# Transformer block: two feed-forwards, gated linear attention, indexed top-k attention

A Trainium2 kernel in Tile, and a series of changes to it. Each change is traced through the code, then its result is given.

The block runs a feed-forward, a mixer that joins gated linear attention with top-k softmax attention, and a second feed-forward; most matmul operands are split into a high and a low part. The mixer's weight units stream through six `whi` and six `wlo` slots, filled in index order by `need`, and their projections accumulate in the two `pj` slots of `ps_pj`. In the mixer, the generator `fill` (the rest of `gla_items(1)`, then `dq_steps`) is stepped between the steps of `side`, which is `gla(1)`; `side` is stepped once before `gla_items(1)` sets `g_in[1]`, so that first step reads nothing from it. `in_order` chains the TensorE instructions of that stretch in code order. When `side` is drained, its two last `po` tiles also take `pj` slots, and its `og` tiles share the tags `og0` and `og1` with the `part` tiles of `stage_split`.

## The inputs

The reference program's inputs, by name, type and shape:

~~~text
x: float32 [1, 1024, 1024]
w_in: float32 [1, 1024, 3672]
w_gla_a2: float32 [1, 16, 256]
b_gla_a: float32 [1, 256]
gla_norm_g: float32 [1, 128]
w_out: float32 [1, 1024, 1024]
ffn1_w_gu: float32 [1, 1024, 5632]
ffn1_w_down: float32 [1, 2816, 1024]
ffn2_w_gu: float32 [1, 1024, 5632]
ffn2_w_down: float32 [1, 2816, 1024]
ln1_g: float32 [1, 1024]
ln1_b: float32 [1, 1024]
ln2_g: float32 [1, 1024]
ln2_b: float32 [1, 1024]
ln3_g: float32 [1, 1024]
ln3_b: float32 [1, 1024]
~~~

## The kernel

This version passes the check below. Parts that the changes do not touch are left out, as marked.

~~~python
from contextlib import ExitStack, contextmanager
import concourse.bass as bass
import concourse.tile as tile
from concourse import mybir
from concourse.masks import make_identity
F32 = mybir.dt.float32
F32R = mybir.dt.float32r
BF16 = mybir.dt.bfloat16
F16 = mybir.dt.float16
I32 = mybir.dt.int32
U8 = mybir.dt.uint8
AF = mybir.ActivationFunctionType
ALU = mybir.AluOpType
PSUM = bass.MemoryType.PSUM
DRAM = bass.MemoryType.DRAM
P = 128
T = 1024
D = 1024
KD = D // P
FF = 2816
NF = FF // P
NB = T // P
HT = T // 2
HP = P // 2
TOPK = 256
ALPHA = 2.0**0.25
LN_EPS = 1e-5
RMS_EPS = 1e-6
NEG = -3.0e38
DROP = -1.0e30
RING = 6
C_GQ, C_GK, C_GV, C_GG, C_GA = 0, 256, 512, 1024, 1536
C_DQ, C_DK, C_DV, C_IQ, C_IK, C_END = 1552, 2064, 2576, 3088, 3600, 3672
R_IW, R_GA = 64, 96
class Weights:
# ... lines 36 to 43 left out
    def add(self, view, loads, clear=False):
        self.descs.append((view, loads, clear))
        return len(self.descs) - 1
    def need(self, first, last, ring=RING):
        top = min(first + ring - 1, len(self.descs) - 1)
        assert last <= top
        while len(self.made) <= top:
            self._make(len(self.made))
# ... lines 52 to 67 left out
    def get(self, i):
        return self.made[i]
    def raw(self, name):
        self.turn += 1
        pool = self.more if self.more and self.turn % 2 else self.pool
        return pool.tile([P, 1024], F32, tag="raw", name=name, bufs=2)
    def pair(self, name):
        return [
            self.pool.tile([P, 1024], F32R, tag=t, name=f"{t}{name}", bufs=RING) for t in ("whi", "wlo")
        ]
    def split(self, dst, src):
        hi, lo = dst
        self.nc.scalar.activation(hi, src, AF.Copy)
        self.nc.vector.tensor_sub(lo, src, hi)
def v_cols(t):
    return t.rearrange("p (k f) -> p k f", k=KD)
def v_rows(t):
    return t.rearrange("p (k f) -> p k f", k=2)
def v_flat(t):
    return t
def whole(v):
    return v
class Block:
    def __init__(self, ctx, tc, aps):
# ... lines 92 to 96 left out
        E = ctx.enter_context
        self.const = E(tc.tile_pool(name="const", bufs=1))
        self.small = E(tc.tile_pool(name="small", bufs=3))
        self.dram = E(tc.tile_pool(name="dram", bufs=1, space=DRAM))
        self.wpool = E(tc.tile_pool(name="wpool", bufs=1))
        self.ps_pj = E(tc.tile_pool(name="ps_pj", bufs=2, space=PSUM))
        self.ps_tp = E(tc.tile_pool(name="ps_tp", bufs=2, space=PSUM))
        self.ident = self.const.tile([P, P], F32, name="ident")
        make_identity(nc, self.ident)
        self.neghalf = self.const.tile([P, 4], F32, name="neghalf")
# ... lines 107 to 114 left out
    def in_order(self, *engines):
        body = self.nc.cur_bb.bb.instructions
        last = body[-1]
        yield
        body = self.nc.cur_bb.bb.instructions
        start = next(k for k in reversed(range(len(body))) if body[k] is last) + 1
        prev = {}
        for i in body[start:]:
            if i.engine in (engines or (mybir.EngineType.PE,)) and i.name not in self.loose:
                if i.engine in prev:
                    self.tc.add_manual_dep(
                        i,
                        prev[i.engine].name,
                        mybir.DependencyInfo(mybir.DependencyClass.NoSync, mybir.DependencyReason.DATA),
                        reason="in_order",
                    )
                prev[i.engine] = i
# ... lines 132 to 138 left out
    def uid(self, s):
        self._ntile += 1
        return f"{s}_{self._ntile}"
    def new_half(self, slot, names=("xh", "xl"), shape=(P, KD, HT), dt=F32R):
        return [
            self.xpool.tile(list(shape), dt, tag=f"{s}{slot}", name=self.uid(s), bufs=1) for s in names
        ]
    def new_xT(self, slots=(0, 1)):
        halves = [self.new_half(i) for i in slots]
        return [[h[j] for h in halves] for j in range(2)]
    def split_T(self, src, b, xT, k0=0, k1=KD):
# ... lines 150 to 152 left out
        for g in range(k0, k1, 4):
            pt = self.ps_tp.tile([P, 4, P], F32, tag="tp", name=self.uid("tp"))
# ... lines 155 to 158 left out
    def split_cat(self, c, b, xT):
        self.split_T(c, b, xT, k1=4)
        xh, xl = [x[b // 4][:, 4:8, (b % 4) * P : (b % 4) * P + P] for x in xT]
        dsa = c[:, 512:].rearrange("p (k t) -> p k t", k=4)
        self.nc.scalar.activation(xh, dsa, AF.Copy)
        self.nc.vector.tensor_sub(xl, dsa, xh)
    def rsqrt(self, dst, src, n):
        self.nc.gpsimd.tensor_tensor(dst, src, self.neghalf[:, :n], ALU.pow)
    def bcast_row(self, pool, src, name):
        t = pool.tile([P, D], F32, tag=name, name=self.uid(name), bufs=1)
        self.tc.keep_in_program_order(self.nc.sync.dma_start(t, src.to_broadcast([P, D])))
        return t
    def layer_norm(self, t, g_bc, b_bc, scale=1.0, st=None):
        nc = self.nc
        made = st is not None
        if not made:
            st = self.small.tile([P, 2, 6], F32, tag="st", name=self.uid("st"))
            for c in range(2):
                nc.vector.bn_stats(st[:, c, :], t[:, c * 512 : (c + 1) * 512])
        mv = self.small.tile([P, 2], F32, tag="mv", name=self.uid("mv"))
        nc.vector.bn_aggr(mv, st)
        ve = self.small.tile([P, 1], F32, tag="ve", name=self.uid("ve"))
        nc.vector.tensor_scalar(ve, mv[:, 1:2], LN_EPS / scale**2, None, ALU.add)
        rs = self.small.tile([P, 1], F32, tag="rs", name=self.uid("rs"))
# ... lines 183 to 188 left out
        else:
            nb = self.small.tile([P, 1], F32, tag="nb", name=self.uid("nb"))
# ... lines 191 to 194 left out
    DOWN = (("A11", "11"), ("S2", "T2"), ("A12", "21"), ("S4", "22"), ("S1", "T1"), ("S3", "T3"), ("A22", "T4"))
    def two_sums(self, hl, first, second):
        for i, name in enumerate((first, second)):
            self.sums[name] = [t[:, 4 * i : 4 * i + 4, :] for t in hl]
    def turn_in(self, src, j, name):
        pt = self.ps_tp.tile([P, 4, P], F32, tag="tp", name=self.uid("tp"))
        for k in range(4):
            self.nc.tensor.transpose(pt[:, k, :], src[:, k * P : (k + 1) * P], self.ident)
        self.w.split([t[:, :, j * P : (j + 1) * P] for t in self.sums[name]], pt)
    def feed(self, b, t):
        names = ("12", "22") if b >= NB // 2 else ("11", "21")
        for i, name in enumerate(names):
            self.turn_in(t[:, i * 512 : i * 512 + 512], b % 4, name)
# ... lines 208 to 222 left out
    def quad_weights(self, r, out):
        G = self.nc.gpsimd
# ... lines 225 to 251 left out
    def bank(self, ps):
        pool, tag, n = ((ps, "y", 2), (ps, "z", 2), (self.ps_pj, "pj", 2))[self.turn % 3]
        self.turn += 1
        return pool.tile([P, HT], F32, tag=tag, name=self.uid("pq"), bufs=n)
    def c_tile(self, cp, name):
        i = self.made_c % sum(n for _, n in cp)
        self.made_c += 1
        pool, n = cp[0] if i < cp[0][1] else cp[1]
        return pool.tile([P, HT], F32, tag="c", name=self.uid(name), bufs=n)
    def quad(self, a, weights, ps, cp):
        nc = self.nc
        V = nc.vector
        def product(left, right):
            bank = self.bank(ps)
            self.product(bank, a[left], right)
            return bank
        def tile(name):
            return self.c_tile(cp, name)
# ... lines 270 to 288 left out
    def gate_up(self, w_gu, first, fills, ps, cp, h_dram, w_down, t_dram):
        nc = self.nc
        V = nc.vector
        def fill(items):
            assert not self.fill
            self.step = 0
            self.fill = list(items)
        def quad(g, i):
            a = {}
            w = self.quad_weights(self.quad_raw(w_gu, i * FF + 2 * g * P), a)
            next(w)
            return self.quad(a, w, ps, cp)
# ... lines 301 to 344 left out
    def down_sums(self, w_down, t_dram, i):
        nc = self.nc
        G = nc.gpsimd
# ... lines 348 to 360 left out
    def down(self, w_down, h_dram, t_dram, ps, load, after_block, after_all=None, ordered=None):
        nc = self.nc
        V = nc.vector
# ... lines 364 to 381 left out
        def upto(n):
            while len(made) < min(n, len(self.DOWN) * ng):
                made.append(prepare(*divmod(len(made), ng)))
# ... lines 385 to 390 left out
        def res(c, y):
            V.scalar_tensor_tensor(c, c, 2.0 * ALPHA, y, ALU.mult, ALU.add)
        def inc(c, y):
            V.tensor_add(c, c, y)
        def stat(b, c):
            if b not in stats:
                stats[b] = self.small.tile([P, 2, 6], F32, tag="stats", name=self.uid("st"), bufs=NB)
            V.bn_stats(stats[b][:, c, :], acc[b][:, c * 512 : (c + 1) * 512])
# ... lines 399 to 441 left out
        for m, (name, _) in enumerate(self.DOWN):
            pools = ((self.ps_tp, "tp"), (self.ps_pj, "pj")) if m % 2 else ((ps, "z"), (ps, "y"))
            out = [pool.tile([P, 512], F32, tag=t, name=self.uid("pd"), bufs=2) for pool, t in pools for _ in range(2)]
# ... lines 445 to 469 left out
        def cols(c0):
            return w_in[:, c0 : c0 + P].rearrange("(k p) f -> p k f", p=P)
# ... lines 472 to 527 left out
    def proj_feat(self, u, i, xT, m=P):
        return list(self.proj_steps(u, i, xT, m))[-1]
    def proj_steps(self, u, i, xT, m=P):
        nc = self.nc
        xh, xl = xT[0][i], xT[1][i]
        wh, wl = self.w.get(u)
        pt = self.ps_pj.tile([P, 512], F32, tag="pj", name=self.uid("pf"))
        for k in range(KD):
            nc.tensor.matmul(pt[:m], wh[:, k, :m], xh[:, k, :], start=(k == 0), stop=False)
            nc.tensor.matmul(pt[:m], wh[:, k, :m], xl[:, k, :], start=False, stop=False)
            nc.tensor.matmul(pt[:m], wl[:, k, :m], xh[:, k, :], start=False, stop=(k == KD - 1))
            yield pt
    def proj_tok(self, u, b, xT):
        return list(self.tok_steps(u, b, xT))[-1]
    def tok_steps(self, u, b, xT):
        nc = self.nc
        cols = slice((b % 4) * P, (b % 4) * P + P)
        xh, xl = xT[0][b // 4], xT[1][b // 4]
        pt = self.ps_pj.tile([P, 512], F32, tag="pj", name=self.uid("pt"))
        for k in range(KD):
            wh, wl = self.w.get(u + k // 2)
            nc.tensor.matmul(pt, xh[:, k, cols], wh[:, k % 2, :], start=(k == 0), stop=False)
            nc.tensor.matmul(pt, xh[:, k, cols], wl[:, k % 2, :], start=False, stop=False)
            nc.tensor.matmul(pt, xl[:, k, cols], wh[:, k % 2, :], start=False, stop=(k == KD - 1))
            yield pt
    def index_parts(self, u, xT, ip, mT, between, later):
        nc = self.nc
        ik_hi = ip[0].tile([P, T], F32R, name="ik_hi")
        ik_lo = ip[0].tile([P, T], F32R, name="ik_lo")
        iq = []
        self.w.need(u["m"], u["iq"][3])
        for i in range(2):
            ts = slice(i * HT, (i + 1) * HT)
            iq.append([ip[i].tile([P, HT], F32R, name=f"iq{i}{h}") for h in range(8)])
# ... lines 562 to 585 left out
    def index_weights(self, mT, wI, half):
        nc = self.nc
        pw = self.ps_tp.tile([P, 4, 32], F32, tag="tp", name=self.uid("pw"))
# ... lines 589 to 594 left out
    def index_scores(self, b, parts, wI, ip, sp, ps, scores):
# ... lines 596 to 598 left out
        sc = scores[b] = sp.tile([P, n], F32, name=f"score{b}")
        w = n if n <= 512 else n // 2
        for c0 in range(0, n, w):
            for h in range(8):
                pt = ps[h % 2].tile([P, 512], F32, tag="ps", name=self.uid("ps"))
# ... lines 604 to 606 left out
                r = ip.tile([P, 512], F32, tag="relu", name=self.uid("relu"), bufs=2)
# ... lines 608 to 618 left out
    def search_keys(self, scores, keep, sp, tp):
        nc = self.nc
        V = nc.vector
        turn = sp.tile([P, 32], I32, name="turn")
        for i in range(31):
            nc.gpsimd.memset(turn[:, i : i + 1], (1 << i) | (1 << i >> 1))
        nc.gpsimd.memset(turn[:, 31:32], 1 << 30)
        V.tensor_scalar(turn[:, 31:32], turn[:, 31:32], -1, None, ALU.bitwise_xor)
        state = []
        for gi, grp in enumerate(((2, 3, 4, 5), (6,), (7,))):
            s = {"blocks": grp, "act": gi >= 1, "id": gi, "n": (grp[-1] + 1) * P}
            t = keep.tile([P, 3, len(grp)], I32, name=f"search{gi}")
            s.update((k, t[:, j, :]) for j, k in enumerate(("ge", "thr", "cnt")))
            state.append(s)
        def count(s, value):
            count = s["cnt"].bitcast(F32)
            for j, b in enumerate(s["blocks"]):
                n = (b + 1) * P
                thr = s["thr"].bitcast(F32)[:, j : j + 1]
                cnt = count[:, j : j + 1]
                if s["act"]:
                    junk = tp.tile([P, 2 * T], BF16, tag="work", name=self.uid("junk"), bufs=1)
                    nc.scalar.activation(junk[:, :n], scores[b], AF.Sign, bias=thr, scale=-1.0, accum_out=cnt)
                else:
                    junk = sp.tile([P, s["n"]], U8, tag=f"junk{s['id']}", name=self.uid("junk"), bufs=1)
                    V.tensor_scalar(junk[:, :n], scores[b], thr, None, ALU.is_ge, ALU.add, accum_out=cnt)
            if s["act"]:
                V.tensor_scalar(s["ge"], count, float(s["n"] - 2 * TOPK + 1), value, ALU.is_le, ALU.mult)
            else:
                V.tensor_scalar(s["ge"], count, TOPK - 0.5, value, ALU.is_ge, ALU.mult)
        for s in state:
            V.memset(s["thr"], 0)
        for s in state:
            count(s, -1.0)
            V.tensor_scalar(s["thr"], s["ge"], turn[:, 31:32], None, ALU.bitwise_xor)
        for p in range(30, -1, -1):
            for s in state:
                count(s, float(1 << p))
                xor = (ALU.bitwise_xor, ALU.bitwise_xor)
                if len(s["blocks"]) == 1:
                    V.tensor_scalar(s["thr"], s["thr"], turn[:, p : p + 1], s["ge"], *xor)
                else:
                    V.scalar_tensor_tensor(s["thr"], s["thr"], turn[:, p : p + 1], s["ge"], *xor)
        found = {}
        for s in state:
            for j, b in enumerate(s["blocks"]):
                found[b] = (s["thr"].bitcast(F32)[:, j : j + 1], s["act"])
        return found
    def keep_keys(self, b, score, found, one, big):
        V = self.nc.vector
        n = (b + 1) * P
        tau, act = found
        if act:
            self.next_above(tau, score, n, big)
        work = big().bitcast(F16).rearrange("p (c w) -> p c w", c=2)
        eq, cum = work[:, 0, :n], work[:, 1, :n]
        above = self.small.tile([P, 1], F32, tag="mx", name=self.uid("above"))
        V.tensor_scalar(cum, score, tau, None, ALU.is_gt, ALU.add, accum_out=above)
        V.tensor_scalar(eq, score, tau, None, ALU.is_equal)
        left = self.small.tile([P, 1], F32, tag="nm", name=self.uid("left"))
        V.tensor_scalar(left, above, -1.0, float(TOPK), ALU.mult, ALU.add)
        V.tensor_tensor_scan(cum, one.to_broadcast([P, n]), eq, 0.0, ALU.mult, ALU.add)
        V.scalar_tensor_tensor(eq, cum, left, eq, ALU.is_le, ALU.mult)
        V.tensor_scalar(cum, score, tau, None, ALU.is_gt)
        V.tensor_add(eq, eq, cum)
        bias = score.bitcast(BF16)[:, :n]
        V.tensor_scalar(bias, eq, -1.0, -DROP, ALU.add, ALU.mult)
        return bias
    def next_above(self, tau, score, n, big):
        V = self.nc.vector
        drop = big()
        cnt = self.small.tile([P, 1], F32, tag="mx", name=self.uid("na_cnt"))
        V.tensor_scalar(drop[:, :n], score, tau, None, ALU.is_gt, ALU.add, accum_out=cnt)
        V.tensor_scalar(drop[:, :n], score, tau, -NEG, ALU.is_le, ALU.mult)
        low = self.small.tile([P, 1], F32, tag="nm", name=self.uid("na_low"))
# ... lines 694 to 703 left out
        more = self.small.tile([P, 1], I32, tag="more", name=self.uid("na_more"), bufs=1)
        V.tensor_scalar(more, cnt, TOPK - 0.5, None, ALU.is_ge)
        V.copy_predicated(tau, more, low)
    def gla_masks(self, pool):
        nc = self.nc
        V = nc.vector
        col = pool.tile([P, P], I32, name="mcol")
        row = pool.tile([P, P], I32, name="mrow")
# ... lines 712 to 715 left out
        for s in range(6):
            L = 1 << s
            a = pool.tile([P, HP // L, L], I32, tag=f"ma{s % 2}", name=self.uid("ma"), bufs=1)
# ... lines 719 to 721 left out
            masks[L] = self.const.tile([P, HP // L, L], U8, name=f"mask{L}")
            V.tensor_scalar(masks[L], a, 1, None, ALU.is_equal)
        return masks
    def gla_pair(self, p, g, gp, go, sgp, ps, masks, consts, o_dram):
        nc = self.nc
        V = nc.vector
        mT, wa2, ba, ones, heads, kz, qz, qe = consts
        bT = gp.tile([P, T], F32, tag="bT", name=self.uid("bT"), bufs=1)
        az = [gp.tile([P, HT], F32, tag="ee", name=self.uid("az"), bufs=2) for _ in range(2)]
        mz = kz
        for i in range(2):
            pz = ps[0].tile([P, 512], F32, tag="ps", name=self.uid("pz"))
# ... lines 734 to 760 left out
        ebl = gp.tile([P, NB], F32, tag="ebl", name=self.uid("ebl"), bufs=2)
        nc.scalar.activation(ebl, bT.rearrange("p (b t) -> p b t", t=P)[:, :, P - 1], AF.Exp, scale=1.0 / 16)
        def turned_keys(i):
# ... lines 764 to 767 left out
            else:
                el = gp.tile([P, HT], F32, tag="ee", name=self.uid("el"), bufs=2)
                ke = kz[0]
            V.tensor_sub(el.rearrange("p (n t) -> p n t", t=P), bv[:, :, P - 1 : P].to_broadcast([P, 4, P]), bv)
            nc.scalar.activation(el, el, AF.Exp, scale=1.0 / 16)
            nc.gpsimd.tensor_mul(ke, gk[:, ts], el)
            pk = self.ps_tp.tile([P, 4, P], F32, tag="tp", name=self.uid("pk"))
            for j in range(4):
                nc.tensor.transpose(pk[:, j, :], ke[:, j * P : (j + 1) * P], self.ident)
            if not p:
                kt = gp.tile([P, 4, P], F32, tag="ee", name=self.uid("kt"), bufs=2)
            nc.scalar.activation(kt, pk, AF.Copy)
            return kt
        def states_of(i, kt):
            last = NB - 1 - 4 * i
            pkv = self.ps_tp.tile([P, 4, P], F32, tag="tp", name=self.uid("pkv"))
            for j in range(min(4, last)):
                for h in range(2):
                    rows = slice(h * 64, h * 64 + 64)
                    nc.tensor.matmul(
                        pkv[rows, j, :], kt[:, j, rows], gv[:, 4 * i + j, h * P : (h + 1) * P], start=True, stop=True
                    )
            del states[:-1]
            for j in range(min(4, last)):
                b = 4 * i + j
                new = gp.tile([P, P], F32, tag="state", name=self.uid("state"), bufs=5)
# ... lines 794 to 798 left out
        for i in range(2):
# ... lines 800 to 805 left out
            at = go.tile([P, 4, 2, P], F32, tag="at", name=self.uid("at"), bufs=1)
            for step, L in enumerate((0, 64, 32, 16, 8, 4, 2, 1)):
                if p and L == 4:
                    kt = turned_keys(i)
                if L == 8:
                    eb = gp.tile([P, HT], F32, tag="ee", name=self.uid("eb"), bufs=2)
                    nc.scalar.activation(eb, bT[:, ts], AF.Exp, scale=1.0 / 16)
                    V.tensor_mul(qe[0][:HP], gq[:HP, ts], eb[:HP])
                    nc.gpsimd.tensor_mul(qe[1][HP:], gq[HP:, ts], eb[HP:])
                if L == 0:
                    qk = kz[1]
                    nc.gpsimd.tensor_mul(qk, gk[:, ts], gq[:, ts])
                    pd = ps[0].tile([P, 8], F32, tag="ps", name=self.uid("pd"))
                    for j in range(4):
# ... lines 820 to 830 left out
                ee = gp.tile([P, HT], F32, tag="ee", name=self.uid("ee"), bufs=2)
# ... lines 832 to 837 left out
                kv, qv, ev, zv = [
                    t.rearrange("p (n s l) -> p n s l", s=2, l=L) for t in (gk[:, ts], gq[:, ts], ee, kk)
                ]
                nc.gpsimd.tensor_mul(zv[:, :, 0, :], kv[:, :, 0, :], ev[:, :, 0, :])
                V.tensor_mul(qq.rearrange("p (n l) -> p n l", l=L), qv[:, :, 1, :], ev[:, :, 1, :])
                pa = [t.tile([P, 4, HP], F32, tag="ps", name=self.uid("pa")) for t in ps]
# ... lines 844 to 854 left out
                for h in range(2):
                    if L == HP:
                        nc.scalar.activation(at[:HP, :, h, HP:], pa[h][:HP], AF.Copy)
                    else:
# ... lines 859 to 862 left out
                        )
                if p and L == 2:
                    states_of(i, kt)
                yield
            if p == 1 and i == 1:
                po = [self.ps_pj.tile([P, 4, P], F32, tag="pj", name=self.uid("po")) for _ in range(2)]
            else:
                po = [t.tile([P, 4, P], F32, tag="ps", name=self.uid("po")) for t in ps]
            for j in range(4):
                b = 4 * i + j
                tk = slice(j * P, (j + 1) * P)
                for h in range(2):
                    vcols = slice(h * P, (h + 1) * P)
                    nc.tensor.matmul(po[h][:, j, :], at[:, j, h, :], gv[:, b, vcols], start=True, stop=(b == 0))
                if b > 0:
                    for h in range(2):
# ... lines 879 to 881 left out
            for h in range(2):
                ss = go.tile([P, 4], F32, tag="ss", name=self.uid("ss"), bufs=2)
                og = sgp.tile([P, 4, P], F32, tag=f"og{h}", name=self.uid("og"))
                sq = go.tile([P, P], BF16, tag="sq", name=self.uid("sq"), bufs=1)
# ... lines 886 to 888 left out
                rs = go.tile([P, 4], F32, tag="grs", name=self.uid("grs"), bufs=2)
                self.rsqrt(rs, ss, 4)
                for j in range(4):
                    V.scalar_tensor_tensor(
                        og[:, j, :],
                        po[h][:, j, :],
                        rs[:, j : j + 1],
                        gg[:, 4 * i + j, h * P : (h + 1) * P],
                        ALU.mult,
                        ALU.mult,
# ... lines 899 to 916 left out
    def attend(self, kst, vt, bias, q_dram, qp, ep, tp, rp, ps, begin, end):
        nc = self.nc
        V = nc.vector
        sums, es, ets, out = {}, {}, {}, {}
        def logits(x):
            if x >= 8 * NB:
                return
            b, h = divmod(x, 8)
# ... lines 925 to 927 left out
            if h == 0:
                sums[b] = tp.tile([P, 8], F32, tag="sm", name=self.uid("sm"), bufs=2)
# ... lines 930 to 932 left out
            pl = ps.tile([P, 2, 512], F32, tag="lg", name=self.uid("lg"), bufs=2)
# ... lines 934 to 938 left out
            e = ep[x % 3].tile([P, T], F32, tag="e", name=self.uid("e"), bufs=1)
            mx = self.small.tile([P, 1], F32, tag="mx", name=self.uid("mx"))
# ... lines 941 to 950 left out
            nm = self.small.tile([P, 1], F32, tag="nm", name=self.uid("nm"))
# ... lines 952 to 954 left out
        def turned(x):
# ... lines 956 to 958 left out
            for g in range(0, b + 1, 4):
                m = min(4, b + 1 - g)
                pt = self.ps_tp.tile([P, 4, P], F32, tag="tp", name=self.uid("tpe"))
                for i in range(m):
                    nc.tensor.transpose(pt[:, i, :], e[:, (g + i) * P : (g + i + 1) * P], self.ident)
                et = tp.tile([P, 4, P], F32, tag="et", name=self.uid("et"), bufs=4)
# ... lines 965 to 969 left out
        def values(p):
            b, q = divmod(p, 4)
            if q == 0:
                out[b] = self.ps_pj.tile([P, 4, P], F32, tag="pj", name=self.uid("pv"))
# ... lines 974 to 984 left out
        def divided(b, cat):
            dsa = cat[:, 512:].rearrange("p (k t) -> p k t", k=4)
            V.tensor_copy(dsa, out.pop(b))
            rc = rp.tile([P, 8], F32, tag="rc", name=self.uid("rc"), bufs=2)
            V.reciprocal(rc, sums.pop(b))
            rb = self.ps_tp.tile([P, 4, P], F32, tag="tp", name=self.uid("rb"))
# ... lines 991 to 996 left out
        with self.in_order():
            for x in range(3):
                logits(x)
            for p in range(4 * NB):
                b, q = divmod(p, 4)
                if q == 0:
                    cat = begin(b)
                    if b + 1 < NB and b + 1 not in self.q_tiles:
                        self.load_q(b + 1, q_dram, qp[(b + 1) % 2])
                turned(2 * p)
# ... lines 1007 to 1014 left out
    def run(self):
        nc, tc, a = self.nc, self.tc, self.a
        x, out = a["x"], a["out"]
        w_in, w_out = a["w_in"][0], a["w_out"][0]
        um = self.mixer_units(w_in, w_out)
        self.w.spare = range(um["gvg", 0], um["out"][0] + 4)
        x1_dram = self.dram.tile([T, D], F32, name="x1_dram")
        og_dram = self.dram.tile([T, 512], F32, name="og_dram")
        q_dram, k_dram = [
            [[self.dram.tile([512, HT], F32, name=f"{t}_{s}{i}") for s in ("hi", "lo")] for i in range(2)]
            for t in ("q", "k")
        ]
        dv_dram = [self.dram.tile([HT, 512], F32, name=f"dv_dram{i}") for i in range(2)]
        with tc.tile_pool(name="masks", bufs=1, reuse_waits="tile") as mkp:
            masks = self.gla_masks(mkp)
        h_dram = [
            [self.dram.tile([7, P, HT], F32, name=f"h{n}_dram{g}") for g in range(NF // 2)] for n in range(2)
        ]
        t_dram = [
            [self.dram.tile([2, P, D], F32, name=f"t{n}_dram{g}") for g in range(NF // 2)] for n in range(2)
        ]
        x2_dram = self.dram.tile([T, D], F32, name="x2_dram")
        firsts, seconds = range(NB // 2), range(NB // 2, NB)
        def front(n, first, blocks, held, left, ps, early, fed):
            V, G = nc.vector, nc.gpsimd
            def t(b, half):
                return blocks[b][:, half * 512 : half * 512 + 512]
            def turned(j, name):
                src = {"T1": (j, 0), "T3": (j + 4, 0), "T2": (j + 4, 1), "T4": (j, 1)}
                src.update({"21": (j, 1), "12": (j + 4, 0), "22": (j + 4, 1)})
                def item():
# ... lines 1046 to 1050 left out
                    if (j, name) == (0, "T1"):
                        held.pop().close()
                        pool = left.enter_context(tc.tile_pool(name=f"t1_{n}", bufs=1, reuse_waits="tile"))
                        self.sums["T1"] = [pool.tile([P, 4, HT], F32R, name=f"t1{p}_{n}") for p in ("h", "l")]
                    self.turn_in(t(*src[name]), j, name)
                    if (j, name) == (3, "T4"):
                        held.pop().close()
                        cp.append((left.enter_context(tc.tile_pool(name=f"prod{n}", bufs=1, reuse_waits="tile")), 8))
                return item
            def spread(at, gap, items):
                return [(at + int(gap * i), turned(*item)) for i, item in enumerate(items)]
            cp = [(left.enter_context(tc.tile_pool(name=f"early{n}", bufs=1, reuse_waits="tile")), 6)]
            self.made_c = 0
# ... lines 1064 to 1075 left out
            )
            next(work)
            return work
        def back(n, ps, src, norm, after_block, *more):
            kept, st = ExitStack(), ExitStack()
            pools = {
                t: x.enter_context(tc.tile_pool(name=f"{t}{n}", bufs=1, side="right", reuse_waits="tile"))
# ... lines 1083 to 1085 left out
            def load():
                acc = [pools["acc_a" if b < 4 else "acc_b"].tile([P, D], F32, name=f"acc{n}_{b}") for b in range(NB)]
                for b in range(NB):
                    nc.sync.dma_start(acc[b], src[b * P : (b + 1) * P, :])
                ln.extend(self.bcast_row(pools["ln"], a[f"{norm}_{t}"], f"{t}_bc") for t in ("g", "b"))
                return acc, [pools["u"].tile([P, HT], F32, name=f"u{n}_{r}") for r in range(4)]
# ... lines 1092 to 1096 left out
        def two_pools(name):
            held, tiles = [], {}
            for which, bs in (("first", firsts), ("second", seconds)):
                held.append(ExitStack())
                pool = held[-1].enter_context(tc.tile_pool(name=f"{name}_{which}", bufs=1, side="right", reuse_waits="tile"))
                tiles.update((b, pool.tile([P, D], F32, name=f"{name}{b}")) for b in bs)
            return held, tiles
        def half_pair(pool, name):
            return [pool.tile([P, KD, HT], F32R, name=f"{name}{p}") for p in ("h", "l")]
        def more_raw(n):
            st = ExitStack()
            st.callback(lambda: setattr(self.w, "more", None))
            self.w.more = st.enter_context(tc.tile_pool(name=f"raw{n}", bufs=1, side="right", reuse_waits="tile"))
            return st
# ... lines 1111 to 1113 left out
        ps_ff = ff_stack.enter_context(tc.tile_pool(name="ps_ff1", bufs=1, space=PSUM, reuse_waits="tile"))
        with ExitStack() as st:
            xp = st.enter_context(tc.tile_pool(name="sums1", bufs=1, reuse_waits="tile"))
# ... lines 1117 to 1134 left out
            for _ in work:
                pass
        xp_stack = ExitStack()
        self.xpool = xp_stack.enter_context(tc.tile_pool(name="xpool", bufs=1, reuse_waits="tile"))
        x1T = self.new_xT()
        def norm1(b, acc, ln, st):
            self.layer_norm(acc[b], *ln, scale=0.5, st=st)
            nc.sync.dma_start(x1_dram[b * P : (b + 1) * P, :], acc[b])
        ordered = ExitStack()
        rest, kept = back(1, ps_ff, x[0], "ln1", norm1, lambda b, k, acc: self.split_T(acc[b], b, x1T, k, k + 4), ordered)
        ff_stack.close()
        cat_stack = ExitStack()
        with ExitStack() as s2:
            bp = s2.enter_context(tc.tile_pool(name="bias", bufs=1, reuse_waits="tile"))
            sp = bp
            bias = {b: bp.tile([P, (b + 1) * P], BF16, name=f"bias{b}") for b in range(TOPK // P)}
            one = bp.tile([P, 1], F16, name="one")
# ... lines 1152 to 1155 left out
            with ExitStack() as s3:
                mp = s3.enter_context(tc.tile_pool(name="mix", bufs=1, reuse_waits="tile"))
                ps = [
                    s3.enter_context(tc.tile_pool(name=f"ps_mix{i}", bufs=2, space=PSUM, reuse_waits="tile"))
                    for i in range(2)
                ]
                mT = mp.tile([P, T], F32, name="mT")
                wa2 = mp.tile([P, 256], F32, name="wa2")
                nc.sync.dma_start(wa2[R_GA : R_GA + 16, :], a["w_gla_a2"][0])
                ba = mp.tile([P, 2], F32, name="ba")
                nc.sync.dma_start(ba, a["b_gla_a"][0].rearrange("(t p) -> p t", p=P))
                gn = mp.tile([P, P], F32, name="gn")
                nc.sync.dma_start(gn, a["gla_norm_g"].to_broadcast([P, P]))
                ones = mp.tile([P, 1], F32, name="onesf")
                nc.gpsimd.memset(ones, 1.0)
                s4 = ExitStack()
                ip = [s4.enter_context(tc.tile_pool(name="idx0", bufs=1, reuse_waits="tile"))]
                rest, acc = rest
                def turned():
                    for b in range(4, NB):
                        rest[b - 4]()
                        if b > 4:
                            self.split_T(acc[b - 1], b - 1, x1T)
                        yield
                    self.split_T(acc[b], b, x1T)
                scores, later = {}, []
                parts = self.index_parts(um, x1T, ip, mT, turned(), later)
                next(parts)
                kept.close()
                raw_stack.close()
                ip += [s4.enter_context(tc.tile_pool(name=f"idx{i}", bufs=1, reuse_waits="tile")) for i in (1, 2)]
                wI = ip[2].tile([P, NB, 8], F32, name="wI")
                def early(parts):
                    self.index_weights(mT, wI, 0)
                    for b in range(TOPK // P, 4):
                        yield from self.index_scores(b, parts, wI, ip[2], sp, ps, scores)
                later.append(early)
                parts = next(parts)
                ordered.close()
                gqk = s3.enter_context(tc.tile_pool(name="gqk", bufs=1, side="right", reuse_waits="tile"))
                sgp = s3.enter_context(tc.tile_pool(name="stage", bufs=2, side="right", reuse_waits="tile"))
                def stage_split(pt, dst, t, i):
                    part = [sgp.tile([P, 512], F32R, tag=f"og{j}", name=self.uid("part")) for j in range(2)]
                    nc.scalar.activation(part[0], pt, AF.Copy)
                    nc.vector.tensor_sub(part[1], pt, part[0])
                    for j in range(2):
                        nc.sync.dma_start(dst[i][j][t * P : (t + 1) * P, :], part[j].bitcast(F32))
                def dk_items():
                    for t, u in enumerate(um["dk"]):
                        self.w.need(u, u)
                        for i in range(2):
                            stage_split(self.proj_feat(u, i, x1T), k_dram, t, i)
                            yield
                tkp = s3.enter_context(tc.tile_pool(name="search", bufs=1, side="right", reuse_waits="tile"))
                with s4:
                    self.index_weights(mT, wI, 1)
                    side = dk_items()
                    for b in range(4, NB):
                        for _ in range(2):
                            next(side)
                        for _ in self.index_scores(b, parts, wI, ip[2], sp, ps, scores):
                            pass
                tp = s3.enter_context(tc.tile_pool(name="topk", bufs=1, reuse_waits="tile"))
                gp = s3.enter_context(tc.tile_pool(name="gla", bufs=1, reuse_waits="tile"))
                go = s3.enter_context(tc.tile_pool(name="gla_out", bufs=1, reuse_waits="tile"))
                qz = [gp.tile([P, HT // 2], F32, name=f"qz{j}") for j in range(2)]
                kz = [gp.tile([P, HT], F32, name=f"kz{j}") for j in range(2)]
                heads = gp.tile([P, 2], F32, name="heads")
# ... lines 1224 to 1226 left out
                qe = [go.tile([P, HT], F32, name=f"qe{h}") for h in range(2)]
                for h in range(2):
                    nc.gpsimd.memset(qe[h][(1 - h) * HP : (2 - h) * HP], 0.0)
                consts = (mT, wa2, ba, ones, heads, kz, qz, qe)
                g_in = {}
                def gla_items(p):
                    gq = gqk.tile([P, T], F32, tag="gq", name=f"gq{p}", bufs=1)
                    gk = gqk.tile([P, T], F32, tag="gk", name=f"gk{p}", bufs=1)
                    gv = go.tile([P, NB, 256], F32, tag="gv", name=f"gv{p}", bufs=1)
                    gg = go.tile([P, NB, 256], F32, tag="gg", name=f"gg{p}", bufs=1)
                    g_in[p] = (gq, gk, gv, gg)
                    for dst, u, sc in ((gq, um["gq", p], 0.125), (gk, um["gk", p], 1.0)):
                        self.w.need(u, u)
                        for i in range(2):
                            pt = self.proj_feat(u, i, x1T)
                            nc.scalar.activation(dst[:, i * HT : (i + 1) * HT], pt, AF.Copy, scale=sc)
                            yield
                    u = um["gvg", p]
                    self.w.need(u, u + 3, RING - 2 * p)
                    for b in range(NB):
                        if p and b in (4, 6):
                            self.w.need(u + b // 2 + 2, u + b // 2 + 2, 1)
                        for k, pt in enumerate(self.tok_steps(u, b, x1T)):
                            if k < KD - 1:
                                yield
                        nc.scalar.activation(gv[:, b, :], pt[:, 0:256], AF.Copy)
                        nc.scalar.activation(gg[:, b, :], pt[:, 256:512], AF.Copy)
                        if b < NB - 1:
                            yield
                    nc.scalar.activation(gg, gg, AF.Silu)
                    for b in range(0, NB, 2):
                        gv2 = gg[:, b : b + 2, :].rearrange("p b (h f) -> p (b h) f", h=2)
                        (nc.vector if p else nc.gpsimd).tensor_mul(gv2, gv2, gn.unsqueeze(1).to_broadcast([P, 4, P]))
                    yield
                def dv_items():
                    u = um["dv"]
                    self.w.need(u, u + 3)
                    for b in range(NB):
                        st = sgp.tile([P, 512], F32, tag="og0", name=self.uid("stage"))
                        nc.scalar.activation(st, self.proj_tok(u, b, x1T), AF.Copy)
                        nc.sync.dma_start(dv_dram[b // 4][b % 4 * P : (b % 4 + 1) * P, :], st)
                        yield
                def dq_steps():
                    for i in range(2):
                        for t, u in enumerate(um["dq"]):
                            for k, pt in enumerate(self.proj_steps(u, i, x1T)):
                                if i == 0 and t < 2 and k == 3:
                                    self.w.need(um["dq"][t + 2], um["dq"][t + 2], 1)
                                if k < KD - 1:
                                    yield
                            stage_split(pt, q_dram, t, i)
                            yield
                def gla(p):
                    return self.gla_pair(p, g_in, gp, go, sgp, ps, masks, consts, og_dram)
                for _ in gla_items(0):
                    pass
                self.interleave(dv_items(), gla(0), 3)
                side = gla(1)
                next(side)
                items = gla_items(1)
                for _ in range(4):
                    next(items)
                def fill():
                    yield from items
                    yield from dq_steps()
                fill = fill()
                with self.in_order():
                    for n in (14,) + (6,) * 7 + (8, 0, 0, 0) + (7,) * 8:
                        next(side)
                        for _ in range(n):
                            next(fill)
                    for _ in side:
                        pass
                for _ in fill:
                    pass
                found = self.search_keys(scores, bp, tkp, tp)
                for b in scores:
                    bias[b] = self.keep_keys(
                        b, scores[b], found[b], one, lambda: tp.tile([P, T], F32, tag="work", name=self.uid("keep"), bufs=1)
                    )
            vp0 = cat_stack.enter_context(tc.tile_pool(name="att_v0", bufs=1, side="right", reuse_waits="tile"))
            catp = cat_stack.enter_context(tc.tile_pool(name="cat", bufs=4, side="right", reuse_waits="tile"))
            q0, e0, e1, tp, q1, e2, vp, rp = [
                s2.enter_context(tc.tile_pool(name=n, bufs=1, reuse_waits="tile"))
# ... lines 1311 to 1315 left out
            for i, pool in enumerate((q0, q1)):
                qq = pool.tile([P, 8, P], F32R, name=f"qq{i}")
                ql = pool.tile([P, 2, 4, P], F32R, name=f"ql{i}")
# ... lines 1319 to 1322 left out
            vt = [p.tile([P, 4, 512], F32, name=f"vt{i}") for i, p in enumerate((vp0, vp))]
            def load_keys(i):
                cs = slice(i * HT, (i + 1) * HT)
                for e in range(2):
                    for j in range(2):
                        r0 = 64 * (e ^ j)
                        src = k_dram[i][j].rearrange("(q e d) t -> e d q t", e=2, d=64)
                        nc.sync.dma_start(kst[e][r0 : r0 + 64, :, cs].bitcast(F32), src[e])
                nc.sync.dma_start(vt[i], dv_dram[i].rearrange("(b t) f -> t b f", t=P))
# ... lines 1332 to 1334 left out
            with tc.tile_pool(name="ps_att", bufs=1, space=PSUM, reuse_waits="tile") as ps:
                def begin(b):
                    c = catp.tile([P, D], F32, tag="cat", name=self.uid("cat"))
                    cat.append(c)
                    nc.sync.dma_start(c[:, 0:512], og_dram[b * P : (b + 1) * P, :])
                    if b == 0:
                        self.w.need(um["out"][0], um["out"][0] + 3)
# ... lines 1342 to 1344 left out
                def end(b, c):
                    if b < 4:
                        self.split_cat(c, b, [[c0[0]], [c0[1]]])
                    if 0 < b < 5:
                        half = x1_dram[(b - 1) * P : b * P, 0:512]
                        xh = scores[NB - 1][:, 512:]
                        nc.sync.dma_start(xh, half)
                        pt = self.proj_tok(um["out"][0], b - 1, [[c0[0]], [c0[1]]])
                        nc.vector.scalar_tensor_tensor(xh, xh, ALPHA, pt, ALU.mult, ALU.add)
                        nc.sync.dma_start(half, xh)
                self.attend(kst, vt, bias, q_dram, qp, ep, tp, rp, ps, begin, end)
        with ExitStack() as st, ExitStack() as ff_stack:
            xp = st.enter_context(tc.tile_pool(name="sums2", bufs=1, reuse_waits="tile"))
            ln_stack = ExitStack()
            lp = ln_stack.enter_context(tc.tile_pool(name="ln2", bufs=1, reuse_waits="tile"))
# ... lines 1360 to 1362 left out
            catT = [[c0[j], c1[j]] for j in range(2)]
            u = um["out"][0]
            self.w.need(u, u + 3)
            for b in range(4, NB):
                self.split_cat(cat[b], b, catT)
                half = x1_dram[b * P : (b + 1) * P, 0:512]
                xh = lp.tile([P, 512], F32, tag="xh", name=self.uid("x1h"), bufs=2)
# ... lines 1370 to 1375 left out
            held, acc = two_pools("x2_")
            for b in range(NB):
                nc.sync.dma_start(acc[b], x1_dram[b * P : (b + 1) * P, :])
            u = um["out"][1]
            self.w.need(u, u + 3)
            raw = [self.quad_raw(a["ffn2_w_gu"][0], c) for c in (0, FF)]
            first = [self.plain_weights(raw[0])]
            self.two_sums(half_pair(xp, "b2_"), "11", "21")
            self.turn = 0
            ps_ff = ff_stack.enter_context(tc.tile_pool(name="ps_ff2", bufs=1, space=PSUM, reuse_waits="tile"))
            ordered = ExitStack()
            ordered.enter_context(self.in_order())
            for b in range(NB):
                pt = self.proj_tok(u, b, catT)
                nc.vector.scalar_tensor_tensor(acc[b][:, 512:], acc[b][:, 512:], ALPHA, pt, ALU.mult, ALU.add)
# ... lines 1391 to 1401 left out
            for _ in work:
                pass
            st.close()
            xp_stack.close()
# ... lines 1406 to 1411 left out
            raw_stack.close()
    def interleave(self, main, side, n, rest=True):
        for _ in main:
            for _ in range(n):
                next(side, None)
        if rest:
            for _ in side:
                pass
INS = [
    "x",
# ... lines 1422 to 1437 left out
def emit(tc, aps):
    with ExitStack() as ctx:
        Block(ctx, tc, aps).run()
def kernel(**inputs):
# ... lines 1442 to 1446 left out
    for name in INS:
        arr = np.ascontiguousarray(inputs[name])
        arrays[f"in_{name}_dram"] = arr
        aps[name] = nc.dram_tensor(
            f"in_{name}_dram", arr.shape, mybir.dt.from_np(arr.dtype), kind="ExternalInput"
        ).ap()
    aps["out"] = nc.dram_tensor("out_0_dram", (1, T, D), F32, kind="ExternalOutput").ap()
# ... lines 1454 to 1458 left out
~~~

## The check

Each version is built for the chip and then run in the instruction-level simulator with its race detector on. The run must end, and the outputs must be finite and agree with the reference within bounds. A version can fail by a data race (a PSUM bank conflict among them), a semaphore race, a deadlock, NaN or inf, wrong values, a read of memory that it has not written, or a refusal by the build. The simulator fills memory that was never written with NaN and refuses most reads of bytes that still belong to an earlier tile. Tile gives a tile its slot at its first write; tiles of one tag take their slots in the order in which the code first writes them, while other ready work may be reordered; a deadlock over slots is found when the kernel is built.

## Change 1, to the kernel above

~~~diff
--- before.py
+++ after.py
@@ -1291,7 +1291,8 @@
                     yield from dq_steps()
                 fill = fill()
                 with self.in_order():
-                    for n in (14,) + (6,) * 7 + (8, 0, 0, 0) + (7,) * 8:
+                    next(fill)
+                    for n in (7,) * 8 + (8, 0, 0, 0) + (6,) * 8:
                         next(side)
                         for _ in range(n):
                             next(fill)
~~~

The change redistributes how many `fill` steps follow each step of `side`, taking one `fill` step before the loop and fewer in its last eight rounds. Two things are to be checked: whether both `po` tiles of tag `pj` can get slots at the point `fill` has reached when `side` is drained, and whether `gla_pair` reads `gv` and `gg` only after `gla_items(1)` has written what it needs.

Four steps of `items` are spent on `gq` and `gk`, so `fill` begins with eight blocks of 8 steps, 64 in all. Eight `dq` units of 8 steps follow, each with `stage_split` before its last yield. The loop takes 1 + 56 + 8 + 48 = 113 steps, and 113 − 64 = 49 = 6 × 8 + 1. The seventh unit stands open with 3 of 24 matmuls. Its `pt` holds one `pj` slot, `po[0]` takes the other, and `po[1]` waits.

That `pt` is freed only by `stage_split`, whose `part` tiles use tags `og0` and `og1` and come in code after the `og` tiles of the drained `side`. `og` reads `po[0]`, one 2 KiB bank, so it waits for all its matmuls. `in_order` puts `po[0][:, 1, :]` behind `po[1][:, 0, :]`, which needs the slot of `pt`. The circle is closed.

`states_of(0, kt)` runs no earlier than round six, after 36 steps; blocks 0 to 3 take 32. `gg` is finished at step 64, in round nine, as with 14 + 42 + 8. That place holds.

Verdict: it deadlocks.

Result: the version deadlocked.

~~~text
DeadlockException: Deadlock detected!
Tile po_1080_8716 (needed by I-8718, InstMatmult from kernel.py::876) is waiting for a slot of tag 'pj' of pool 'ps_pj' (bufs=2); all of that tag's slots are held by pf_1078_8711, po_1079_8715.
Tile lg_1325_9609 (needed by I-9610, InstMatmult from kernel.py::937) is waiting for a slot of tag 'lg' of pool 'ps_att' (bufs=2); all of that tag's slots are held by lg_1317_9591, lg_1321_9600.
Tile rw_1829_11670 (needed by I-11671, InstDMACopy from kernel.py::212) is waiting for a slot of tag 'raw' of pool 'wpool' (bufs=2); all of that tag's slots are held by raw34_9662, raw36_11662.
[cut]
~~~

## Change 2, to the kernel above

~~~diff
--- before.py
+++ after.py
@@ -1232,32 +1232,26 @@
                 def gla_items(p):
                     gq = gqk.tile([P, T], F32, tag="gq", name=f"gq{p}", bufs=1)
                     gk = gqk.tile([P, T], F32, tag="gk", name=f"gk{p}", bufs=1)
-                    gv = go.tile([P, NB, 256], F32, tag="gv", name=f"gv{p}", bufs=1)
-                    gg = go.tile([P, NB, 256], F32, tag="gg", name=f"gg{p}", bufs=1)
-                    g_in[p] = (gq, gk, gv, gg)
                     for dst, u, sc in ((gq, um["gq", p], 0.125), (gk, um["gk", p], 1.0)):
                         self.w.need(u, u)
                         for i in range(2):
                             pt = self.proj_feat(u, i, x1T)
                             nc.scalar.activation(dst[:, i * HT : (i + 1) * HT], pt, AF.Copy, scale=sc)
                             yield
+                    gv = go.tile([P, NB, 256], F32, tag="gv", name=f"gv{p}", bufs=1)
+                    gg = go.tile([P, NB, 256], F32, tag="gg", name=f"gg{p}", bufs=1)
+                    g_in[p] = (gq, gk, gv, gg)
                     u = um["gvg", p]
-                    self.w.need(u, u + 3, RING - 2 * p)
+                    self.w.need(u, u + 3)
                     for b in range(NB):
-                        if p and b in (4, 6):
-                            self.w.need(u + b // 2 + 2, u + b // 2 + 2, 1)
-                        for k, pt in enumerate(self.tok_steps(u, b, x1T)):
-                            if k < KD - 1:
-                                yield
+                        for pt in self.tok_steps(u, b, x1T):
+                            yield
                         nc.scalar.activation(gv[:, b, :], pt[:, 0:256], AF.Copy)
                         nc.scalar.activation(gg[:, b, :], pt[:, 256:512], AF.Copy)
-                        if b < NB - 1:
-                            yield
                     nc.scalar.activation(gg, gg, AF.Silu)
                     for b in range(0, NB, 2):
                         gv2 = gg[:, b : b + 2, :].rearrange("p b (h f) -> p (b h) f", h=2)
                         (nc.vector if p else nc.gpsimd).tensor_mul(gv2, gv2, gn.unsqueeze(1).to_broadcast([P, 4, P]))
-                    yield
                 def dv_items():
                     u = um["dv"]
                     self.w.need(u, u + 3)
@@ -1269,29 +1263,27 @@
                 def dq_steps():
                     for i in range(2):
                         for t, u in enumerate(um["dq"]):
-                            for k, pt in enumerate(self.proj_steps(u, i, x1T)):
-                                if i == 0 and t < 2 and k == 3:
-                                    self.w.need(um["dq"][t + 2], um["dq"][t + 2], 1)
-                                if k < KD - 1:
-                                    yield
+                            for pt in self.proj_steps(u, i, x1T):
+                                yield
                             stage_split(pt, q_dram, t, i)
-                            yield
                 def gla(p):
                     return self.gla_pair(p, g_in, gp, go, sgp, ps, masks, consts, og_dram)
                 for _ in gla_items(0):
                     pass
                 self.interleave(dv_items(), gla(0), 3)
-                side = gla(1)
-                next(side)
                 items = gla_items(1)
                 for _ in range(4):
                     next(items)
+                side = gla(1)
+                next(side)
                 def fill():
                     yield from items
+                    self.w.need(um["dq"][0], um["dq"][3])
                     yield from dq_steps()
                 fill = fill()
                 with self.in_order():
-                    for n in (14,) + (6,) * 7 + (8, 0, 0, 0) + (7,) * 8:
+                    next(fill)
+                    for n in (7,) * 8 + (8, 0, 0, 0) + (7,) * 7 + (9,):
                         next(side)
                         for _ in range(n):
                             next(fill)
@@ -1337,8 +1329,6 @@
                     c = catp.tile([P, D], F32, tag="cat", name=self.uid("cat"))
                     cat.append(c)
                     nc.sync.dma_start(c[:, 0:512], og_dram[b * P : (b + 1) * P, :])
-                    if b == 0:
-                        self.w.need(um["out"][0], um["out"][0] + 3)
                     if b == 1:
                         load_keys(1)
                     return c
@@ -1346,6 +1336,8 @@
                     if b < 4:
                         self.split_cat(c, b, [[c0[0]], [c0[1]]])
                     if 0 < b < 5:
+                        if b == 1:
+                            self.w.need(um["out"][0], um["out"][0] + 3)
                         half = x1_dram[(b - 1) * P : b * P, 0:512]
                         xh = scores[NB - 1][:, 512:]
                         nc.sync.dma_start(xh, half)
~~~

The change allocates `gv` and `gg` later, moves yields ahead of the evacuations, replaces piecemeal `self.w.need` calls with wider ones, and sets new step counts. Two things are to be checked: whether `g_in[1]` is set and its `gv` and `gg` are final before `gla_pair` reads them, and whether both `po` tiles can get `pj` slots at the point `fill` has reached when `side` is drained.

`g_in[1]` is now set in the fifth step of `items`, which is `next(fill)`, ahead of the loop's first `next(side)`. The earlier `next(side)` reads nothing from it, since the kernel makes that step before `gla_items(1)` exists. Block 3 is evacuated at step 33, and `states_of(0, kt)` comes after at least 36. `Silu` and the product with `gn` fall in step 65 = 1 + 56 + 8, the end of round nine, where 14 + 42 + 8 also put them. This place holds.

After the 64 block yields, each `dq` unit has 8 yields, and its `stage_split` runs on the next resume. The loop takes 1 + 56 + 8 + 49 + 9 = 123 steps; 59 = 7 × 8 + 3, so the eighth unit has issued 9 of 24 matmuls. Its `pt` and `po[0]` fill both `pj` slots.

`po[1]` needs `pt` evacuated. That writes `part`, of tags `og0` and `og1`, which must follow the `og` tiles of `side`. `og` needs all of `po[0]`, whose `j = 1` matmul stands behind `po[1]`'s first in `in_order`. Nothing can move.

Verdict: it deadlocks.

Result: the version deadlocked.

~~~text
DeadlockException: Deadlock detected!
Tile po_1083_8771 (needed by I-8773, InstMatmult from kernel.py::876) is waiting for a slot of tag 'pj' of pool 'ps_pj' (bufs=2); all of that tag's slots are held by pf_1081_8760, po_1082_8770.
Tile lg_1325_9627 (needed by I-9628, InstMatmult from kernel.py::937) is waiting for a slot of tag 'lg' of pool 'ps_att' (bufs=2); all of that tag's slots are held by lg_1317_9609, lg_1321_9618.
Tile rw_1831_11674 (needed by I-11675, InstDMACopy from kernel.py::212) is waiting for a slot of tag 'raw' of pool 'wpool' (bufs=2); all of that tag's slots are held by raw36_11662, rw_1829_11670.
If the tiles on a line above must be live at the same time, raise bufs= for their tag or give some of them another tag.
  line 1446, in kernel: with tile.TileContext(nc, schedule_with_timeline_sim=True) as tc:
~~~

## Change 3, to the kernel above

~~~diff
--- before.py
+++ after.py
@@ -1242,10 +1242,8 @@
                             nc.scalar.activation(dst[:, i * HT : (i + 1) * HT], pt, AF.Copy, scale=sc)
                             yield
                     u = um["gvg", p]
-                    self.w.need(u, u + 3, RING - 2 * p)
+                    self.w.need(u, u + 3)
                     for b in range(NB):
-                        if p and b in (4, 6):
-                            self.w.need(u + b // 2 + 2, u + b // 2 + 2, 1)
                         for k, pt in enumerate(self.tok_steps(u, b, x1T)):
                             if k < KD - 1:
                                 yield
@@ -1270,8 +1268,6 @@
                     for i in range(2):
                         for t, u in enumerate(um["dq"]):
                             for k, pt in enumerate(self.proj_steps(u, i, x1T)):
-                                if i == 0 and t < 2 and k == 3:
-                                    self.w.need(um["dq"][t + 2], um["dq"][t + 2], 1)
                                 if k < KD - 1:
                                     yield
                             stage_split(pt, q_dram, t, i)
@@ -1281,17 +1277,18 @@
                 for _ in gla_items(0):
                     pass
                 self.interleave(dv_items(), gla(0), 3)
-                side = gla(1)
-                next(side)
                 items = gla_items(1)
                 for _ in range(4):
                     next(items)
+                side = gla(1)
+                next(side)
                 def fill():
                     yield from items
+                    self.w.need(um["dq"][0], um["dq"][3])
                     yield from dq_steps()
                 fill = fill()
                 with self.in_order():
-                    for n in (14,) + (6,) * 7 + (8, 0, 0, 0) + (7,) * 8:
+                    for n in (7,) * 8 + (8, 0, 0, 0) + (7,) * 8:
                         next(side)
                         for _ in range(n):
                             next(fill)
@@ -1337,8 +1334,6 @@
                     c = catp.tile([P, D], F32, tag="cat", name=self.uid("cat"))
                     cat.append(c)
                     nc.sync.dma_start(c[:, 0:512], og_dram[b * P : (b + 1) * P, :])
-                    if b == 0:
-                        self.w.need(um["out"][0], um["out"][0] + 3)
                     if b == 1:
                         load_keys(1)
                     return c
@@ -1346,6 +1341,8 @@
                     if b < 4:
                         self.split_cat(c, b, [[c0[0]], [c0[1]]])
                     if 0 < b < 5:
+                        if b == 1:
+                            self.w.need(um["out"][0], um["out"][0] + 3)
                         half = x1_dram[(b - 1) * P : b * P, 0:512]
                         xh = scores[NB - 1][:, 512:]
                         nc.sync.dma_start(xh, half)
~~~

The change requests weights in wider `self.w.need` calls, starts `gla(1)` after four steps of `gla_items(1)`, evens the step counts, and moves the `out` request into `end`. Two things are to be checked: whether each `whi` and `wlo` slot is refilled only after its earlier unit's last matmul, and whether both `po` tiles can get `pj` slots where `fill` stands when `side` is drained.

Tags `whi` and `wlo` have `bufs=RING`, six slots, and `need` makes units in index order up to `first + 5`. Unit n takes the slot of n − 6, so such a call replaces only units below its `first`. At `need(u, u + 3)`, the `gq` and `gk` matmuls of pair 1 were issued in the four steps of `items`. At `need(um["dq"][0], um["dq"][3])`, `yield from items` has ended, so every `gvg` matmul is issued; the four `dq` units stay resident for both values of `i`. At the call in `end`, `fill` is exhausted, and `proj_tok` for `um["out"][0]` follows the call. For its slot, each refill waits only on matmuls issued earlier.

The loop takes 56 + 8 + 56 = 120 steps. The blocks use 64: block 3 is evacuated at step 32, against at least 35 steps before `states_of(0, kt)`, and `gg` is finished at step 64, in round nine, as with 14 + 42 + 8. The other 56 = 7 × 8, so `fill` stands behind the seventh unit's `stage_split`. Both latest `pj` tiles have their evacuations in code before the drain, and their `part` tiles precede the `og` tiles. `po[0]` and `po[1]` take the two slots, and the eighth unit's tile follows them.

Verdict: it passes the check.

Result: the version passed the check.

## Change 4, on top of change 3

~~~diff
--- before.py
+++ after.py
@@ -1241,21 +1241,20 @@
                             pt = self.proj_feat(u, i, x1T)
                             nc.scalar.activation(dst[:, i * HT : (i + 1) * HT], pt, AF.Copy, scale=sc)
                             yield
+                    gv = go.tile([P, NB, 256], F32, tag="gv", name=f"gv{p}", bufs=1)
+                    gg = go.tile([P, NB, 256], F32, tag="gg", name=f"gg{p}", bufs=1)
+                    g_in[p] = (gq, gk, gv, gg)
                     u = um["gvg", p]
                     self.w.need(u, u + 3)
                     for b in range(NB):
-                        for k, pt in enumerate(self.tok_steps(u, b, x1T)):
-                            if k < KD - 1:
-                                yield
+                        for pt in self.tok_steps(u, b, x1T):
+                            yield
                         nc.scalar.activation(gv[:, b, :], pt[:, 0:256], AF.Copy)
                         nc.scalar.activation(gg[:, b, :], pt[:, 256:512], AF.Copy)
-                        if b < NB - 1:
-                            yield
                     nc.scalar.activation(gg, gg, AF.Silu)
                     for b in range(0, NB, 2):
                         gv2 = gg[:, b : b + 2, :].rearrange("p b (h f) -> p (b h) f", h=2)
                         (nc.vector if p else nc.gpsimd).tensor_mul(gv2, gv2, gn.unsqueeze(1).to_broadcast([P, 4, P]))
-                    yield
                 def dv_items():
                     u = um["dv"]
                     self.w.need(u, u + 3)
@@ -1267,11 +1266,9 @@
                 def dq_steps():
                     for i in range(2):
                         for t, u in enumerate(um["dq"]):
-                            for k, pt in enumerate(self.proj_steps(u, i, x1T)):
-                                if k < KD - 1:
-                                    yield
+                            for pt in self.proj_steps(u, i, x1T):
+                                yield
                             stage_split(pt, q_dram, t, i)
-                            yield
                 def gla(p):
                     return self.gla_pair(p, g_in, gp, go, sgp, ps, masks, consts, og_dram)
                 for _ in gla_items(0):
@@ -1288,14 +1285,15 @@
                     yield from dq_steps()
                 fill = fill()
                 with self.in_order():
-                    for n in (7,) * 8 + (8, 0, 0, 0) + (7,) * 8:
+                    next(fill)
+                    for n in (7,) * 8 + (8, 0, 0, 0) + (6,) * 8:
                         next(side)
                         for _ in range(n):
                             next(fill)
+                    for _ in fill:
+                        pass
                     for _ in side:
                         pass
-                for _ in fill:
-                    pass
                 found = self.search_keys(scores, bp, tkp, tp)
                 for b in scores:
                     bias[b] = self.keep_keys(
~~~

The change adds a second allocation of `gv` and `gg`, moves yields ahead of the evacuations, alters the step counts, and drains `fill` before `side` inside `in_order`. Two things are to be checked: whether `gla_pair` takes from `g_in` the same `gv` and `gg` that the projections write, and whether every `pj` tile of `fill` can be released before the `po` tiles need its slot.

The first four steps of `items` put the early `gv` and `gg` into `g_in[1]`; nothing writes those tiles, so they take no slot. `next(side)` then runs, but that first step reads no `g_in[1]`: the kernel makes it before `gla_items(1)` exists. `next(fill)` replaces the entry with the second pair before the loop's first `next(side)`, and the projections write that pair. Block 3 is evacuated at step 33, against at least 36 steps before `states_of(0, kt)`. `gg` gets `Silu` and `gn` in step 65 = 1 + 56 + 8, still in round nine. For pair 0, `gla_items(0)` is exhausted before `gla(0)` starts.

The loop makes 1 + 56 + 8 + 48 = 113 steps, and 49 of them are `dq` steps, so the seventh unit is open with 3 of 24 matmuls. `for _ in fill` then issues its other 21 and all of the eighth unit, with both `stage_split` calls, before `side` is drained. Their `part` tiles therefore come before the last `og` tiles, and no evacuation needs `po`. Both `pj` slots are released, and `po[0]` and `po[1]` take them.

Verdict: it passes the check.

Result: the version passed the check.

## Change 5, on top of change 4

~~~diff
--- before.py
+++ after.py
@@ -1232,9 +1232,6 @@
                 def gla_items(p):
                     gq = gqk.tile([P, T], F32, tag="gq", name=f"gq{p}", bufs=1)
                     gk = gqk.tile([P, T], F32, tag="gk", name=f"gk{p}", bufs=1)
-                    gv = go.tile([P, NB, 256], F32, tag="gv", name=f"gv{p}", bufs=1)
-                    gg = go.tile([P, NB, 256], F32, tag="gg", name=f"gg{p}", bufs=1)
-                    g_in[p] = (gq, gk, gv, gg)
                     for dst, u, sc in ((gq, um["gq", p], 0.125), (gk, um["gk", p], 1.0)):
                         self.w.need(u, u)
                         for i in range(2):
@@ -1332,6 +1329,8 @@
                     c = catp.tile([P, D], F32, tag="cat", name=self.uid("cat"))
                     cat.append(c)
                     nc.sync.dma_start(c[:, 0:512], og_dram[b * P : (b + 1) * P, :])
+                    if b == 0:
+                        self.w.need(um["out"][0], um["out"][0] + 3)
                     if b == 1:
                         load_keys(1)
                     return c
@@ -1339,8 +1338,6 @@
                     if b < 4:
                         self.split_cat(c, b, [[c0[0]], [c0[1]]])
                     if 0 < b < 5:
-                        if b == 1:
-                            self.w.need(um["out"][0], um["out"][0] + 3)
                         half = x1_dram[(b - 1) * P : b * P, 0:512]
                         xh = scores[NB - 1][:, 512:]
                         nc.sync.dma_start(xh, half)
~~~

The change removes the earlier of two allocations of `gv` and `gg` in `gla_items`, and moves the `self.w.need` call for `um["out"][0]` from `end` to `begin`. Two things are to be checked: whether `g_in[1]` is set before `gla_pair` first reads it, and whether the `whi` and `wlo` slots taken by the call in `begin` have no matmul of an earlier unit still to come.

With the early pair gone, `g_in[1]` is set after the four `gq` and `gk` yields, so in the fifth step of `items`. The four calls of `next(items)` stop just short of it, and `next(side)` follows. That first step reads no `g_in[1]`, because the kernel makes it before `gla_items(1)` exists. `next(fill)` is the fifth step and stands ahead of the loop's first `next(side)`, so every later read finds the written pair. `gla_items(0)` is exhausted before `gla(0)` is created.

`need(um["out"][0], um["out"][0] + 3)` makes units up to `um["out"][0] + 5`. With six slots per tag, unit n replaces n − 6, so the units replaced lie below `um["out"][0]`. Their projections are all issued: `gla_items`, `dv_items` and `dq_steps` are exhausted before `attend`, `fill` inside the `in_order` block. The first reader of the new units is `proj_tok(um["out"][0], b - 1, ...)` in `end` for `b` = 1, and `begin(0)` is earlier in code. Units `um["out"][0]` to `um["out"][0] + 3` stay in their slots, since the call stops at `+ 5`.

Verdict: it passes the check.

Result: the version passed the check.

## Change 6, on top of change 3

~~~diff
--- before.py
+++ after.py
@@ -1255,7 +1255,6 @@
                     for b in range(0, NB, 2):
                         gv2 = gg[:, b : b + 2, :].rearrange("p b (h f) -> p (b h) f", h=2)
                         (nc.vector if p else nc.gpsimd).tensor_mul(gv2, gv2, gn.unsqueeze(1).to_broadcast([P, 4, P]))
-                    yield
                 def dv_items():
                     u = um["dv"]
                     self.w.need(u, u + 3)
~~~

The change removes the last `yield` of `gla_items`, so the step that finishes `gg` runs on into the next work of `fill`. Two things are to be checked: whether both `po` tiles of tag `pj` can get slots at the point `dq_steps` has reached when `side` is drained, and whether `gg` has its `Silu` and its product with `gn` before `gla_pair` reads it.

Blocks 0 to 6 of `gla_items(1)` give 8 yields each and block 7 now gives 7, so `items` has 63 after its first four. Each `dq` unit has 8, with `stage_split` before the eighth. The loop takes 56 + 8 + 56 = 120 steps; 120 − 63 = 57 = 7 × 8 + 1. When `side` is drained, the eighth unit has issued 3 of 24 matmuls, and its `pt` holds a `pj` slot. `po[0]` takes the second, and `po[1]` waits for one.

The remaining 21 matmuls lie after `in_order`, but `pt` is freed only when `stage_split` writes `part`. Those tiles have tags `og0` and `og1` and follow the drained `og` tiles in code. The first `og` write needs all of `po[0]`, which is one bank. In the `in_order` chain, `po[0][:, 1, :]` is behind `po[1][:, 0, :]`, and that needs the slot of `pt`. No tile in this circle can be released.

`gg` gets `Silu` and its product with `gn` in step 64, the last of round nine, ahead of the first `dq` matmul. That place holds.

Verdict: it deadlocks.

Result: the version deadlocked.

~~~text
DeadlockException: Deadlock detected!
Tile po_1083_8765 (needed by I-8767, InstMatmult from kernel.py::876) is waiting for a slot of tag 'pj' of pool 'ps_pj' (bufs=2); all of that tag's slots are held by pf_1081_8760, po_1082_8764.
Tile lg_1325_9627 (needed by I-9628, InstMatmult from kernel.py::937) is waiting for a slot of tag 'lg' of pool 'ps_att' (bufs=2); all of that tag's slots are held by lg_1317_9609, lg_1321_9618.
Tile rw_1831_11674 (needed by I-11675, InstDMACopy from kernel.py::212) is waiting for a slot of tag 'raw' of pool 'wpool' (bufs=2); all of that tag's slots are held by raw36_11662, rw_1829_11670.
If the tiles on a line above must be live at the same time, raise bufs= for their tag or give some of them another tag.
  line 1450, in kernel: with tile.TileContext(nc, schedule_with_timeline_sim=True) as tc:
~~~
